# A change to a kernel

A Trainium2 kernel in Tile. Each change is traced through the code before it is run; then its result is given, and at the end why.

## The inputs

From the reference program:

~~~python
D_MODEL = 1024
BATCH = 1
SEQ = 1024
DEPTH = 1
CHUNK = 64
EPS = 1e-6
GLA_HEADS = 4
GLA_DK = 128
GLA_DV = 128
GLA_LOWRANK = 16
GLA_TAU = 16.0
GLA_QK = GLA_HEADS * GLA_DK
GLA_V = GLA_HEADS * GLA_DV
SGU_GROUPS = 4
SGU_GROUP_DIM = 128
SGU_BLOCK = 128
SGU_W = SGU_GROUPS * SGU_GROUP_DIM
PEER_HEADS = 8
PEER_DKEY = 256
PEER_NKEYS = 128
PEER_TOPK = 16
PEER_EXPERTS = PEER_NKEYS * PEER_NKEYS
PEER_TOKEN_BLOCK = 128
IN_COLS = (GLA_QK, GLA_QK, GLA_V, GLA_V, GLA_LOWRANK, SGU_W, SGU_W, D_MODEL, D_MODEL)
IN_WIDTH = sum(IN_COLS)
kernel_name = "hybrid_gla_sgu_peer_block"
_drawn_inputs = setup_inputs
def setup_inputs(seed: int = 0) -> dict:
    key = jax.random.key(seed)
    ks = jax.random.split(key, 24)
    f32 = jnp.float32
    L, D = DEPTH, D_MODEL
    nrm = lambda k, shape, scale: jax.random.normal(k, shape, f32) * scale
    return {
        "x": jax.random.normal(ks[0], (BATCH, SEQ, D), f32),
        "norm1_g": 1.0 + nrm(ks[1], (L, D), 0.02),
        "w_in": nrm(ks[2], (L, D, IN_WIDTH), D ** -0.5),
        "w_gate_up": nrm(ks[3], (L, GLA_LOWRANK, GLA_QK), GLA_LOWRANK ** -0.5),
        "b_gate": 1.0 + nrm(ks[4], (L, GLA_QK), 0.1),
        "gla_norm_g": 1.0 + nrm(ks[5], (L, GLA_V), 0.02),
        "sgu_ln_g": 1.0 + nrm(ks[6], (L, SGU_W), 0.02),
        "sgu_ln_b": nrm(ks[7], (L, SGU_W), 0.02),
        "sgu_w": nrm(ks[8], (L, SGU_GROUPS, SGU_BLOCK, SGU_BLOCK), 0.5 * SGU_BLOCK ** -0.5),
        "sgu_b": 1.0 + nrm(ks[9], (L, SGU_GROUPS, SGU_BLOCK), 0.02),
        "w_branch_a": nrm(ks[10], (L, GLA_V, D), GLA_V ** -0.5),
        "w_branch_b": nrm(ks[11], (L, SGU_W, D), SGU_W ** -0.5),
        "w_out": nrm(ks[12], (L, D, D), D ** -0.5),
        "norm2_g": 1.0 + nrm(ks[13], (L, D), 0.02),
        "peer_wq": nrm(ks[14], (L, D, PEER_HEADS * PEER_DKEY), D ** -0.5),
        "peer_k1": nrm(ks[15], (L, PEER_NKEYS, PEER_DKEY // 2), (PEER_DKEY // 2) ** -0.5),
        "peer_k2": nrm(ks[16], (L, PEER_NKEYS, PEER_DKEY // 2), (PEER_DKEY // 2) ** -0.5),
        "peer_u": nrm(ks[17], (L, PEER_EXPERTS, D), D ** -0.5),
        "peer_v": nrm(ks[18], (L, PEER_EXPERTS, D), PEER_HEADS ** -0.5),
        "final_g": 1.0 + nrm(ks[19], (D,), 0.02),
    }
def setup_inputs(seed=0):
    import zlib
    import numpy as np
    out = dict(_drawn_inputs(seed))
    spreads = {}
    factors = {'gla_norm_g': 64.664,
     'sgu_ln_g': 140.776,
     'sgu_ln_b': 138.804,
     'sgu_b': 65.345,
     'final_g': 22.737,
     'norm2_g': 20.09}
    for name, (base, spread) in spreads.items():
        noise = np.random.default_rng([zlib.crc32(name.encode()), seed]).standard_normal(out[name].shape)
        drawn = base * np.exp(spread * noise) if base else spread * noise
        out[name] = __import__('jax').numpy.asarray(drawn.astype(out[name].dtype))
    for name, factor in factors.items():
        out[name] = (out[name] * factor).astype(out[name].dtype)
    return out
~~~

## The kernel

This version passes the check below. Parts that the changes do not touch are left out, as marked.

~~~python
from contextlib import ExitStack
import concourse.bass as bass
import concourse.tile as tile
from concourse.ap import dram_disjoint_views
from concourse import mybir
from concourse.masks import make_identity
from concourse._compat import with_exitstack
F32 = mybir.dt.float32
F32R = mybir.dt.float32r
BF16 = mybir.dt.bfloat16
I32 = mybir.dt.int32
U32 = mybir.dt.uint32
AF = mybir.ActivationFunctionType
ALU = mybir.AluOpType
AX = mybir.AxisListType
SYNC = mybir.DependencyInfo(mybir.DependencyClass.Sync, mybir.DependencyReason.DATA)
NOSYNC = mybir.DependencyInfo(mybir.DependencyClass.NoSync, mybir.DependencyReason.DATA)
PSUM = bass.MemoryType.PSUM
DRAM = bass.MemoryType.DRAM
P = 128
T = 1024
D = 1024
DC = D // P
NBLK = T // P
EPS = 1e-6
HEADS = 8
TOPK = 16
HK = HEADS * TOPK
NEG = -3.0e38
GROUPS = ("ddd", "dd", "ggg")
HEAD = 38
GSTART = 12
RATE_U0 = .7
SPREAD = 2
GI = 3
GVB = 6
GUB = 3
WZB = 2
ARB = 2
GB_ = 3
RAWB = 3
UAHEAD = 2
VAHEAD = 3
ROWV = 1
RATE_TOPK = 0.9
WRB = 3
RATE_SCAT = 2.5
RATE_ZERO = 0.4
RATE_GATHER = 0.75
RECTS = ((0, 1, 16), (1, 3, 8), (4, 4, 4), (8, 8, 1))
NCAND = sum(na * nb for _, na, nb in RECTS)
CH_SV, CH_K, CH_V, CH_R, CH_SU, CH_Q, CH_GA, CH_GB = 0, 4, 8, 12, 16, 20, 24, 32
@with_exitstack
def block_kernel(ctx: ExitStack, tc: tile.TileContext, a, out):
    nc = tc.nc
    kinds = "".join(GROUPS)
    DB = [b for b in range(NBLK) if kinds[b] == "d"]
    GB = [b for b in range(NBLK) if kinds[b] == "g"]
    NB = len(DB)
    TB = NB * P
    const = ctx.enter_context(tc.tile_pool(name="const", bufs=1))
    keep = ctx.enter_context(tc.tile_pool(name="keep", bufs=1))
    dram = ctx.enter_context(tc.tile_pool(name="dram", bufs=1, space=DRAM))
    pmm = ctx.enter_context(tc.tile_pool(name="pmm", bufs=4, space=PSUM))
    fx0 = ctx.enter_context(ExitStack())
    pools = {"sm": fx0.enter_context(tc.tile_pool(name="psm", bufs=4, space=PSUM))}
    fr = fx0.enter_context(tc.tile_pool(name="fr", bufs=1))
    tkx = ctx.enter_context(ExitStack())
    kd = tkx.enter_context(tc.tile_pool(name="kd", bufs=1, side="right"))
    tk = tkx.enter_context(tc.tile_pool(name="tk", bufs=1, side="right"))
    ident = const.tile([P, P], F32, name="ident")
    make_identity(nc, ident)
    iota_f = const.tile([P, TOPK], F32, name="iota_f")
    nc.gpsimd.iota(iota_f, pattern=[[1, TOPK]], base=0, channel_multiplier=0,
                   allow_small_or_imprecise_dtypes=True)
    h_d = [dram.tile([P, D], F32, name=f"h_d{b}") for b in range(NBLK)]
    n2_d = [dram.tile([P, D], F32, name=f"n2_d{b}") for b in range(NBLK)]
    s_d = [dram.tile([P, 2 * HEADS, P], F32, name=f"s_d{b}") for b in range(NBLK)]
    idx_f, gate = {}, {}
    for b in range(NBLK):
        idx_f[b] = (fr if b in DB else keep).tile([P, HK], F32, name=f"idx_f{b}")
        gate[b] = (kd if b in DB else keep).tile([P, HK], F32, name=f"gate{b}")
    g_d = {b: dram.tile([P * P, P], F32, name=f"g_d{b}") for b in DB}
    g_v = {b: dram_disjoint_views(g_d[b], TOPK) for b in DB}
    col = const.tile([P, 1], F32, name="col")
    nc.gpsimd.iota(col, pattern=[[0, 1]], base=0, channel_multiplier=1, allow_small_or_imprecise_dtypes=True)
    ZW = 256
    zero = fr.tile([P, ZW], F32, name="zero")
    nc.vector.memset(zero, 0.0)
    state0 = fr.tile([P, 4, P], F32, name="state", tag="state", bufs=2)
    nc.vector.memset(state0, 0.0)
    S = {"state": state0}
    last = {}
    def paced(ins):
        if "pe" in last:
            tc.add_manual_dep(ins.ins, last["pe"].name, SYNC, reason="pace")
        return ins.ins
    def queued(ins, engine):
        if engine in last:
            tc.add_manual_dep(ins.ins, last[engine].name, NOSYNC, reason="pace")
    def mm_ps(name):
        t = pmm.tile([P, 512], F32, name=name, tag="mm")
        return t
    def sm_ps(name):
        t = pools["sm"].tile([P, 512], F32, name=name, tag="sm")
        return t
    def rstd_of(pool, ss, scale, n, name):
        v = pool.tile([P, n], F32, name=name + "v", tag=name + "v", bufs=2)
        nc.vector.tensor_scalar(v, ss, scale, EPS, op0=ALU.mult, op1=ALU.add)
        i = pool.tile([P, n], I32, name=name + "i", tag=name + "i", bufs=2)
        nc.vector.tensor_scalar(i, v.bitcast(I32), 1, None, op0=ALU.arith_shift_right)
        r = pool.tile([P, n], F32, name=name + "r", tag=name + "r", bufs=2)
        nc.vector.tensor_scalar(r.bitcast(I32), i, -1.0, float(0x5f3759df), op0=ALU.mult, op1=ALU.add)
        q = pool.tile([P, n], F32, name=name + "q", tag=name + "q", bufs=2)
        for _ in range(3):
            nc.vector.tensor_tensor(q, r, r, op=ALU.mult)
            nc.vector.scalar_tensor_tensor(q, q, -0.5, v, op0=ALU.mult, op1=ALU.mult)
            nc.vector.scalar_tensor_tensor(r, q, 1.5, r, op0=ALU.add, op1=ALU.mult)
        return r
    def square_half(pool, ss, x, half, junk):
        nc.scalar.activation(junk, x[:, half * 512:(half + 1) * 512], AF.Square, accum_out=ss[:, half:half + 1])
    def ss_tile(pool, name):
        return pool.tile([P, 2], F32, name=name + "ss", tag=name + "ss", bufs=3)
    def rstd_rows(pool, ss, name):
        s1 = pool.tile([P, 1], F32, name=name + "s1", tag=name + "s1", bufs=2)
        nc.vector.tensor_tensor(s1, ss[:, 0:1], ss[:, 1:2], op=ALU.add)
        return rstd_of(pool, s1, 1.0 / D, 1, name)
    def scale_rows(o, x, r, g):
        for half in range(2):
            hs = slice(half * 512, (half + 1) * 512)
            nc.vector.scalar_tensor_tensor(o[:, hs], x[:, hs], r, g[:, hs], op0=ALU.mult, op1=ALU.mult)
    def transpose_split(src, hi, lo, nch):
        for c0 in range(0, nch, 4):
            ps = sm_ps("tp")
            for c in range(4):
                nc.tensor.transpose(ps[:, c * P:(c + 1) * P], src[:, (c0 + c) * P:(c0 + c + 1) * P], ident)
            pv = ps.rearrange("p (c t) -> p c t", c=4)
            nc.scalar.activation(hi[:, c0:c0 + 4, :], pv, AF.Copy)
            nc.vector.tensor_tensor(lo[:, c0:c0 + 4, :], pv, hi[:, c0:c0 + 4, :].bitcast(F32), op=ALU.subtract)
    kT = const.tile([P, 2, P], F32, name="kT")
    wgb = fr.tile([17, 512], F32, name="wgb")
    wga = wgb
    mask = fr.tile([P, P], F32, name="mask")
    nc.gpsimd.iota(mask, pattern=[[-1, P]], base=0, channel_multiplier=1,
                   allow_small_or_imprecise_dtypes=True)
    nc.vector.tensor_scalar(mask, mask, 0.0, None, op0=ALU.is_gt)
    nc.vector.memset(mask[64:128, 0:64], 0.0)
    ind = fr.tile([P, 2], F32, name="ind")
    nc.vector.memset(ind, 0.0)
    nc.vector.memset(ind[0:64, 0:1], 1.0)
    nc.vector.memset(ind[64:128, 1:2], 1.0)
    def bcast_row(pool, src, n, name, tag=None, bufs=1):
        t = pool.tile([P, n], F32, name=name, tag=tag or name, bufs=bufs)
        nc.sync.dma_start(t, src.to_broadcast([P, n]))
        return t
    wal = fr.tile([P, DC, 16], F32, name="wal")
    wsp = fr.tile([P, 4, P], F32, name="wsp")
    lnT = fr.tile([P, 2, 4], F32, name="lnT")
    sgb = fr.tile([P, 512], F32, name="sgb")
    gout = fr.tile([P, 512], F32, name="gout")
    def load_constants():
# ... lines 162 to 168 left out
        ones = fr.tile([P, P], F32, name="ones")
# ... lines 170 to 178 left out
    def front_all(groups, pump, after_group):
        TGM = max(len(g) for g in groups) * P
        fx = ExitStack()
        fp = fx.enter_context(tc.tile_pool(name="fp", bufs=1))
        wp = fx.enter_context(tc.tile_pool(name="wp", bufs=2))
        wk = fx.enter_context(tc.tile_pool(name="wk", bufs=2))
        def load_w(src, c0, n):
            hi = wp.tile([P, DC, n * P], F32R, name="whi", tag="whi")
            lo = wp.tile([P, DC, n * P], F32R, name="wlo", tag="wlo")
            for j in range(n):
                raw = wp.tile([P, DC, P], F32, name="wraw", tag="wraw", bufs=WRB)
                nc.sync.dma_start(raw, src[c0 + j])
                sl = slice(j * P, (j + 1) * P)
                nc.scalar.activation(hi[:, :, sl], raw, AF.Copy)
                nc.vector.tensor_tensor(lo[:, :, sl], raw, hi[:, :, sl].bitcast(F32), op=ALU.subtract)
            return hi, lo
        def mm3(ps, lh, ll, rh, rl, n, stop=True):
            for c in range(n):
                nc.tensor.matmul(ps, lh(c), rh(c), start=c == 0, stop=False)
                nc.tensor.matmul(ps, lh(c), rl(c), start=False, stop=False)
                mm = nc.tensor.matmul(ps, ll(c), rh(c), start=False, stop=stop and c == n - 1)
            last["pe"] = mm.ins
            pump(n * 3 * ps.shape[-1] / 2400.0)
        def pair(name, tag, n, TG):
            hi = fp.tile([P, n, TGM], F32R, name=name + "h", tag=tag + "h")
            lo = fp.tile([P, n, TGM], F32R, name=name + "l", tag=tag + "l")
            return hi[:, :, :TG], lo[:, :, :TG]
        def proj_nat(G, src, c0, evac, m):
            mh, ml = m
            for half in range(2):
                hi, lo = load_w(src, c0 + 2 * half, 2)
                for b in range(G["nb"]):
                    bl = slice(b * P, (b + 1) * P)
                    ps = mm_ps("pn")
                    mm3(ps[:, :256], lambda c: mh[:, c, bl], lambda c: ml[:, c, bl],
                        lambda c: hi[:, c, :], lambda c: lo[:, c, :], DC)
                    evac(b, slice(half * 256, (half + 1) * 256), ps[:, :256])
        def proj_tr(G, src, c0, n, evac, m):
            mh, ml = m
            TG = G["TG"]
            for c2 in range(0, n, 2):
                hi, lo = load_w(src, c0 + c2, 2)
                for j in range(2):
                    sl = slice(j * P, (j + 1) * P)
                    ps = mm_ps("pt")
                    mm3(ps[:, :TG], lambda c: hi[:, c, sl], lambda c: lo[:, c, sl],
                        lambda c: mh[:, c, :], lambda c: ml[:, c, :], DC)
                    evac(c2 + j, ps[:, :TG])
        def w5(name):
            t = wk.tile([P, 512], F32, name=name, tag="w5", bufs=4)
            return t
        def per_block(G, name, tag):
            return [fp.tile([P, 512], F32, name=name, tag=f"{tag}{b}") for b in range(G["nb"])]
        def sq():
            t = wk.tile([P, 512], F32, name="sq", tag="sq", bufs=1)
            return t
        def norm1_load(G):
            G["kv"] = []
            for b in range(G["nb"]):
                x = fp.tile([P, D], F32, name="kv", tag=f"kv{b}")
                t0 = (G["g0"] + b) * P
                nc.sync.dma_start(x, a["x"][t0:t0 + P, :])
                G["kv"].append(x)
                if b == 0:
                    G["g1"] = bcast_row(fp, a["g1"], D, "g1", "grow")
        def norm1_rows(G, b):
            x = G["kv"][b]
            ss = ss_tile(wk, "r1")
            for half in range(2):
                square_half(wk, ss, x, half, sq())
            scale_rows(x, x, rstd_rows(wk, ss, "r1"), G["g1"])
        def norm1_tr(G):
            G["n1"] = pair("n1", "nA", DC, G["TG"])
            for b in range(G["nb"]):
                bl = slice(b * P, (b + 1) * P)
                transpose_split(G["kv"][b], G["n1"][0][:, :, bl], G["n1"][1][:, :, bl], DC)
        def sv_proj(G):
            G["sv"] = per_block(G, "sv", "s")
            proj_nat(G, a["wt"], CH_SV, lambda b, sl, ps: nc.scalar.activation(
                G["sv"][b][:, sl], ps, AF.Gelu_apprx_tanh), G["n1"])
        def sgu_block(G, b):
            sv, su, (ybh, ybl) = G["sv"][b], G["su"], G["yb"]
            st = wk.tile([P, 6], F32, name="st", tag="st")
            nc.vector.bn_stats(st, sv)
            mv = wk.tile([P, 2], F32, name="mv", tag="mv")
            nc.vector.bn_aggr(mv, st)
            r = rstd_of(wk, mv[:, 1:2], 1.0, 1, "rv")
            vn = w5("vn")
            nc.vector.tensor_scalar(vn, sv, mv[:, 0:1], r, op0=ALU.subtract, op1=ALU.mult)
            ps = sm_ps("mix")
            t = w5("yb")
            for g in range(4):
                gs = slice(g * P, (g + 1) * P)
                nc.tensor.matmul(ps[:, gs], vn[:, gs], wsp[:, g, :], start=True, stop=True)
                nc.vector.scalar_tensor_tensor(t[:, gs], ps[:, gs], lnT[:, 0, g:g + 1], sgb[:, gs],
                                               op0=ALU.mult, op1=ALU.add)
            bl = slice(b * P, (b + 1) * P)
            yb = t.rearrange("p (g t) -> p g t", g=4)
            nc.vector.tensor_tensor(yb, yb, su[:, :, bl], op=ALU.mult)
            nc.scalar.activation(ybh[:, :, bl], yb, AF.Copy)
            nc.vector.tensor_tensor(ybl[:, :, bl], yb, ybh[:, :, bl].bitcast(F32), op=ALU.subtract)
        def decay_block(G, b):
            bl = slice(b * P, (b + 1) * P)
            zp = sm_ps("zp")
            nc.tensor.matmul(zp, G["alr"][:, bl], wga, start=True, stop=True)
            la = w5("la")
            nc.scalar.activation(la, zp, AF.Abs)
            nc.scalar.activation(la, la, AF.Exp, scale=-1.0)
            return zp, la
        def decay_ln(zp, la):
            nc.scalar.activation(la, la, AF.Ln, bias=1.0)
            nc.vector.scalar_tensor_tensor(la, zp, 0.0, la, op0=ALU.min, op1=ALU.subtract)
        def decay_rest(G, b, la):
            sp = sm_ps("sp")
            nc.tensor.matmul(sp, mask, la, start=True, stop=True)
            nc.scalar.activation(G["kd"][b], sp, AF.Exp, scale=1.0 / 16.0)
            tp = sm_ps("tot")
            for h in range(4):
                nc.tensor.matmul(tp[:, h * 2:h * 2 + 2], la[:, h * P:(h + 1) * P], ind, start=True, stop=True)
            dec = fp.tile([P, 8], F32, name="dec", tag=f"dec{b}")
            nc.scalar.activation(dec, tp[:, 0:8], AF.Exp, scale=1.0 / 16.0)
            G["dec"].append(dec)
        def state_block(G, b):
            kd, vv, dec = G["kd"][b], G["vv"][b], G["dec"][b]
            op = sm_ps("op")
            for ch in range(2):
                c64 = slice(ch * 64, ch * 64 + 64)
                kv = sm_ps("kv")
                for h in range(4):
                    nc.tensor.matmul(kv[:, h * P:(h + 1) * P], kd[c64, h * P:(h + 1) * P],
                                     vv[c64, h * P:(h + 1) * P], start=True, stop=True)
                new = fr.tile([P, 4, P], F32, name="state", tag="state", bufs=2)
                for h in range(4):
                    nc.vector.scalar_tensor_tensor(new[:, h, :], S["state"][:, h, :],
                                                   dec[:, h * 2 + ch:h * 2 + ch + 1],
                                                   kv[:, h * P:(h + 1) * P], op0=ALU.mult, op1=ALU.add)
                S["state"] = new
                for h in range(4):
                    nc.tensor.matmul(op[c64, h * P:(h + 1) * P],
                                     G["qT"][:, h, b * P + ch * 64:b * P + ch * 64 + 64], new[:, h, :],
                                     start=True, stop=True)
            ss = wk.tile([P, 4], F32, name="oss", tag="oss")
            on = vv
            for h in range(4):
                nc.scalar.activation(on[:, h * P:(h + 1) * P], op[:, h * P:(h + 1) * P], AF.Square,
                                     accum_out=ss[:, h:h + 1])
            r = rstd_of(wk, ss, 1.0 / P, 4, "ro")
            for h in range(4):
                hs = slice(h * P, (h + 1) * P)
                nc.scalar.activation(on[:, hs], op[:, hs], AF.Copy, scale=r[:, h:h + 1])
        def branches(G):
            TG, nb, n1 = G["TG"], G["nb"], G["n1"]
            su = fp.tile([P, 4, TGM], F32, name="su", tag="q")
            G["su"] = su[:, :, :TG]
            proj_tr(G, a["wt"], CH_SU, 4, lambda c, ps: nc.scalar.activation(
                G["su"][:, c, :], ps, AF.Gelu_apprx_tanh), n1)
            alr = fp.tile([17, TGM], F32, name="alr")
            nc.vector.memset(alr, 1.0)
            wah = wp.tile([P, DC, P], F32R, name="wah", tag="whi")
            wall = wp.tile([P, DC, P], F32R, name="wall", tag="wlo")
            nc.scalar.activation(wah, n1[0][:, :, 0:P].bitcast(F32), AF.Copy, scale=0.0)
            nc.scalar.activation(wall, n1[0][:, :, 0:P].bitcast(F32), AF.Copy, scale=0.0)
            nc.scalar.activation(wah[:, :, 0:16], wal, AF.Copy)
            nc.vector.tensor_tensor(wall[:, :, 0:16], wal, wah[:, :, 0:16].bitcast(F32), op=ALU.subtract)
            ps = mm_ps("pa")
            mm3(ps[:, :TG], lambda c: wah[:, c, :], lambda c: wall[:, c, :],
                lambda c: n1[0][:, c, :], lambda c: n1[1][:, c, :], DC)
            nc.scalar.activation(alr[0:16, :TG], ps[0:16, :TG], AF.Copy)
            G["alr"], G["dec"] = alr, []
            kv = [fp.tile([P, D], F32, name="kv", tag=f"kv{b}") for b in range(nb)]
            G["kd"] = [t[:, 0:512] for t in kv]
            G["vv"] = [t[:, 512:1024] for t in kv]
            G["yb"] = pair("yb", "yb", 4, TG)
            zl = [decay_block(G, b) for b in range(nb)]
            for zp, la in zl:
                decay_ln(zp, la)
            for b in range(nb):
                decay_rest(G, b, zl[b][1])
            for b in range(nb):
                sgu_block(G, b)
            proj_nat(G, a["wt"], CH_V, lambda b, sl, ps: nc.scalar.activation(G["vv"][b][:, sl], ps, AF.Copy), n1)
            proj_nat(G, a["wt"], CH_K, lambda b, sl, ps: nc.vector.tensor_tensor(
                G["kd"][b][:, sl], G["kd"][b][:, sl], ps, op=ALU.mult), n1)
            qT = fp.tile([P, 4, TGM], F32, name="qT", tag="q")
            G["qT"] = qT
            proj_tr(G, a["wt"], CH_Q, 4, lambda c, ps: nc.scalar.activation(
                qT[:, c, :TG], ps, AF.Copy, scale=float(P) ** -0.5), n1)
            for b in range(nb):
                state_block(G, b)
            G["rs"] = per_block(G, "rs", "s")
            def r_evac(b, sl, ps):
                th = wk.tile([P, 256], F32, name="th", tag="th")
                nc.scalar.activation(th, ps, AF.Tanh, scale=0.5)
                rs = G["rs"][b][:, sl]
                nc.vector.scalar_tensor_tensor(rs, th, 1.0, ps, op0=ALU.add, op1=ALU.mult)
                nc.vector.tensor_tensor(rs, rs, gout[:, sl], op=ALU.mult)
            proj_nat(G, a["wt"], CH_R, r_evac, n1)
            G["ya"] = pair("ya", "ya", 4, TG)
            for b in range(nb):
                bl = slice(b * P, (b + 1) * P)
                nc.vector.tensor_tensor(G["vv"][b], G["vv"][b], G["rs"][b], op=ALU.mult)
                transpose_split(G["vv"][b], G["ya"][0][:, :, bl], G["ya"][1][:, :, bl], 4)
        def merge(G, nxt):
            TG, nb, n1 = G["TG"], G["nb"], G["n1"]
            (yah, yal), (ybh, ybl) = G["ya"], G["yb"]
            mh, ml = pair("m", "nB", DC, TG)
            if nxt:
                norm1_load(nxt)
            for c2 in range(0, DC, 2):
                tgs = {}
                for br, base in ((0, CH_GA), (1, CH_GB)):
                    def g_evac(j, ps):
                        tg = wk.tile([P, TGM], F32, name="tg", tag="tg", bufs=6)
                        nc.scalar.activation(tg[:, :TG], ps, AF.Tanh, scale=0.5)
                        tgs[br, j] = tg[:, :TG]
                    proj_tr(G, a["wt"], base + c2, 2, g_evac, n1)
                wh, wl = load_w(a["wab"], c2, 2)
                for j in range(2):
                    sl = slice(j * P, (j + 1) * P)
                    for br, yh, yl in ((0, yah, yal), (1, ybh, ybl)):
                        pb = mm_ps("pb")
                        mm3(pb[:, :TG], lambda c: wh[:, br * 4 + c, sl], lambda c: wl[:, br * 4 + c, sl],
                            lambda c: yh[:, c, :], lambda c: yl[:, c, :], 4)
                        tg = tgs[br, j]
                        nc.vector.scalar_tensor_tensor(tg, tg, 1.0, pb[:, :TG], op0=ALU.add, op1=ALU.mult)
                    u0, u1 = tgs[0, j], tgs[1, j]
                    nc.vector.tensor_tensor(u0, u0, u1, op=ALU.add)
                    nc.scalar.activation(mh[:, c2 + j, :], u0, AF.Copy)
                    nc.vector.tensor_tensor(ml[:, c2 + j, :], u0, mh[:, c2 + j, :].bitcast(F32),
                                            op=ALU.subtract)
                if nxt and c2 < 2 * nxt["nb"]:
                    norm1_rows(nxt, c2 // 2)
            if nxt:
                norm1_tr(nxt)
            g2 = bcast_row(fp, a["g2"], D, "g2", "grow")
            ht = [fp.tile([P, D], F32, name="ht", tag=("yah", "yal", "ybh")[b]) for b in range(nb)]
            for b in range(nb):
                t0 = (G["g0"] + b) * P
                nc.sync.dma_start(ht[b], a["x"][t0:t0 + P, :])
            ss = [ss_tile(wk, "r2") for b in range(nb)]
            for q2 in range(2):
                def o_evac(b, sl, ps):
                    hs = ht[b][:, q2 * 512 + sl.start:q2 * 512 + sl.stop]
                    nc.vector.scalar_tensor_tensor(hs, ps, 0.5, hs, op0=ALU.mult, op1=ALU.add)
                    if sl.start:
                        square_half(wk, ss[b], ht[b], q2, sq())
                proj_nat(G, a["wo"], 4 * q2, o_evac, (mh, ml))
            for b in range(nb):
                nc.sync.dma_start(h_d[G["g0"] + b], ht[b])
                scale_rows(ht[b], ht[b], rstd_rows(wk, ss[b], "r2"), g2)
                nc.sync.dma_start(n2_d[G["g0"] + b], ht[b])
            if nxt:
                sv_proj(nxt)
            G["n2"] = pair("n2", "nB", DC, TG)
            for b in range(nb):
                bl = slice(b * P, (b + 1) * P)
                transpose_split(ht[b], G["n2"][0][:, :, bl], G["n2"][1][:, :, bl], DC)
        def queries(G):
            TG, nb = G["TG"], G["nb"]
            late = []
            def scores():
                c, qp = late.pop(0)
                sps = sm_ps("sps")
                for b in range(nb):
                    nc.tensor.matmul(sps[:, b * P:(b + 1) * P], qp[:, b * P:(b + 1) * P], kT[:, c % 2, :],
                                     start=True, stop=True)
                sc = wk.tile([P, TGM], F32, name="sc", tag="tg", bufs=6)
                nc.scalar.activation(sc[:, :TG], sps[:, :TG], AF.Copy)
                for b in range(nb):
                    nc.sync.dma_start(s_d[G["g0"] + b][:, c, :], sc[:, b * P:(b + 1) * P])
            def q_evac(c, ps):
                qp = wk.tile([P, TGM], F32, name="qp", tag="tg", bufs=6)
                nc.scalar.activation(qp[:, :TG], ps, AF.Copy)
                if late:
                    scores()
                late.append((c, qp))
            proj_tr(G, a["wq"], 0, 2 * HEADS, q_evac, G["n2"])
            scores()
        Gs, g0 = [], 0
        for ks in groups:
            Gs.append({"g0": g0, "nb": len(ks), "TG": len(ks) * P})
            g0 += len(ks)
        norm1_load(Gs[0])
        for b in range(Gs[0]["nb"]):
            norm1_rows(Gs[0], b)
        norm1_tr(Gs[0])
        sv_proj(Gs[0])
        load_constants()
        for n, G in enumerate(Gs):
            branches(G)
            merge(G, Gs[n + 1] if n + 1 < len(Gs) else None)
            queries(G)
            after_group(G)
        return fx
    def top16(v, ix, s):
        n = s.shape[-1]
        nc.vector.max(v[:, 0:8], s)
        nc.vector.max_index(ix[:, 0:8], v[:, 0:8], s)
        s2 = tk.tile([P, P], F32, name="s2")
        nc.vector.match_replace(out=s2[:, :n], in_to_replace=v[:, 0:8], in_values=s, imm_value=NEG)
        nc.vector.max(v[:, 8:16], s2[:, :n])
        nc.vector.max_index(ix[:, 8:16], v[:, 8:16], s2[:, :n])
    def topk_steps(b):
        vals = tk.tile([P, HK], F32, name="vals")
        pos = tk.tile([P, HK], U32, name="pos")
        ix = tk.tile([P, 2, HK], U32, name="ix")
        for h in range(HEADS):
            hs = slice(h * TOPK, (h + 1) * TOPK)
            s = tk.tile([P, 2, P], F32, name="s")
            nc.sync.dma_start(s, s_d[b][:, 2 * h:2 * h + 2, :])
            v = tk.tile([P, 2, TOPK], F32, name="v")
            for half in range(2):
                top16(v[:, half, :], ix[:, half, hs], s[:, half, :])
            cd = tk.tile([P, NCAND], F32, name="cd")
# ... lines 493 to 503 left out
        xi = tk.tile([P, 2, HK], BF16, name="xi")
# ... lines 505 to 508 left out
        ab = tk.tile([P, 2, HK], F32, name="ab")
# ... lines 510 to 513 left out
        y = tk.tile([P, HK], F32, name="y")
        z = tk.tile([P, HK], F32, name="z")
# ... lines 516 to 523 left out
        for h0 in range(0, HEADS, nh):
            hk = slice(h0 * TOPK, (h0 + nh) * TOPK)
            for half in range(2):
                eq = tk.tile([P, nh, TOPK, TOPK], BF16, name="eq")
# ... lines 528 to 541 left out
        sm = tk.tile([P, HEADS], F32, name="sm")
        nc.vector.tensor_reduce(sm, g, axis=AX.X, op=ALU.add)
        rc = tk.tile([P, HEADS], F32, name="rc")
# ... lines 545 to 547 left out
    def zero_fill():
        for b in DB:
            gv = g_d[b].rearrange("(p r) t -> p (r t)", p=P)
            for q in range(16):
                n = P * P // 16
                paced(nc.sync.dma_start(gv[:, q * n:(q + 1) * n].rearrange("p (r e) -> p r e", e=ZW),
                                        zero.unsqueeze(1).to_broadcast([P, n // ZW, ZW])))
                yield 1.5
    def scatter_steps(b, sx):
        before = []
        for h in range(HEADS):
            adds = []
            for k in range(TOPK):
# ... lines 561 to 564 left out
                if k == 0:
                    for x in before:
                        tc.add_manual_dep(add, x.name, SYNC, reason="adds of the head before")
                else:
                    tc.add_manual_dep(add, adds[0].name, NOSYNC, reason="behind the first add of the head")
                adds.append(add)
                yield 1.12
            before = adds
    def finish(pool, b, x, fg, junk):
        ss = ss_tile(pool, "rf")
        for half in range(2):
            square_half(pool, ss, x, half, junk[:, half * 512:(half + 1) * 512])
        scale_rows(x, x, rstd_rows(pool, ss, "rf"), fg)
        nc.sync.dma_start(out[b * P:(b + 1) * P, :], x)
    def gather_steps(gat):
        ws, iTs, iis, wz = {}, {}, {}, []
        def start_v():
            gv = pools["gatv"]
            for r in range(WZB):
                wz.append(gv.tile([P, 4, 64], F32, name=f"wz{r}"))
                nc.vector.memset(wz[r], 0.0)
            for b in GB:
                tp = sm_ps("wtp")
                nc.tensor.transpose(tp[:, 0:P], idx_f[b], ident)
                iTs[b] = gv.tile([P, P], I32, name=f"iT{b}")
                nc.scalar.activation(iTs[b], tp[:, 0:P], AF.Copy)
            pools["fg"] = bcast_row(gv, a["gf"], D, "fg")
        def u_steps(b):
            ii = gat.tile([P, HK], I32, name="ii", bufs=2)
            nc.vector.tensor_copy(ii, idx_f[b])
            n2 = gat.tile([P, D], F32, name="gn2")
            nc.sync.dma_start(n2, n2_d[b])
            hv = gat.tile([P, HK], F32, name="hv", bufs=2)
            us = []
            def dot():
                u, k = us.pop(0)
                queued(nc.vector.scalar_tensor_tensor(u, u, 1.0, n2, op0=ALU.mult, op1=ALU.mult,
                                                      accum_out=hv[:, k:k + 1]), "dve")
            iis[b] = ii
            for k in range(HK):
                u = gat.tile([P, D], F32, name="gu", bufs=GUB)
# ... lines 606 to 611 left out
            def rest():
                while us:
                    dot()
                w = gat.tile([P, HK], F32, name="w")
                nc.scalar.activation(w, hv, AF.Gelu_apprx_tanh)
                nc.vector.tensor_tensor(w, w, gate[b], op=ALU.mult)
                if b in GB[len(GB) - ROWV:]:
                    ws[b] = w
                    return
                tp = sm_ps("wtp")
                nc.tensor.transpose(tp[:, 0:P], w, ident)
                wT = gat.tile([P, 32, 4], F32, name="wT", bufs=2)
# ... lines 624 to 627 left out
        def v_rows(b):
            ws[b]()
            w = ws[b]
            acc = gat.tile([P, D], F32, name="racc", tag="gu", bufs=GUB)
            nc.sync.dma_start(acc, h_d[b])
            vs = []
            def add():
                v, k = vs.pop(0)
                queued(nc.vector.scalar_tensor_tensor(acc, v, w[:, k:k + 1], acc, op0=ALU.mult, op1=ALU.add), "dve")
            for k in range(HK):
                v = pools["gatv"].tile([P, D], F32, name="gv", bufs=GVB)
# ... lines 639 to 646 left out
            finish(gat, b, acc, pools["fg"], pools["gatv"].tile([P, D], F32, name="gv", bufs=GVB))
            yield 0
        def v_steps(b):
            acc = pools["gv"].tile([P, 2, 512], F32, name="gacc")
            def weights(r):
                if r == 0:
                    ws[b]()
                z = wz[r % WZB]
                queued(nc.scalar.activation(z[:, :, 31:32], ws[b][:, r, :].unsqueeze(2), AF.Copy), "act")
            def products(r, vs):
                z = wz[r % WZB]
                for dh in range(2):
                    for g in range(4):
                        queued(nc.tensor.matmul(acc[32 * g:32 * g + 32, dh, :], z[:, g, 31 - r:63 - r],
                                                vs[g][:, dh * 512:(dh + 1) * 512], start=r == 0, stop=r == 31,
                                                tile_position=(0, 32 * g)), "pe")
            prev = None
            for r in range(32):
                vs = []
                for g in range(4):
                    if g == 2:
                        weights(r)
                    v = pools["gatv"].tile([P, D], F32, name="gv", bufs=GVB)
# ... lines 670 to 679 left out
            res = gat.tile([P, D], F32, name="gres", tag="gu", bufs=GUB)
# ... lines 681 to 690 left out
        for n, b in enumerate(GB):
            its = [v_rows(b) if b in GB[len(GB) - ROWV:] else v_steps(b)] + [u_steps(c) for c in GB[n + 1:n + 2]]
            while its:
                for it in list(its):
# ... lines 695 to 699 left out
    class Queue:
        def __init__(self, rate, turns=False):
            self.its, self.rate, self.credit, self.turns = [], rate, 0.0, turns
            queues.append(self)
        def run(self, us):
            self.credit = min(self.credit, 0.0) + us * self.rate if not self.its else self.credit + us * self.rate
            while self.its and self.credit > 0:
                c = next(self.its[0], None)
                if c is None:
                    self.its.pop(0)
                else:
                    self.credit -= c
                    if self.turns:
                        self.its.append(self.its.pop(0))
    def pump(us):
        for q in queues:
            q.run(us)
    def drain():
        while any(q.its for q in queues):
            pump(10.0)
    def dense(pump, start_u, start_v):
        TP = TB // 2 if TB > 512 else TB
        NP = TB // TP
        with tc.tile_pool(name="dn", bufs=1) as dn:
            nh = dn.tile([P, DC, TB], F32R, name="dnh")
            nl = dn.tile([P, DC, TB], F32R, name="dnl")
            acc = [dn.tile([P, D], F32, name=f"dacc{b}") for b in range(NB)]
            for bb in range(NB):
                tag, bufs = (("raw", RAWB), ("vh", GI))[bb // RAWB]
                n2 = dn.tile([P, D], F32, name="dn2", tag=tag, bufs=bufs)
# ... lines 730 to 732 left out
            def split(dst, src):
                n = 2 if dst == "u" else GI
                hi = dn.tile([P, D], F32R, name=dst + "h", tag=dst + "h", bufs=n)
                lo = dn.tile([P, D], F32R, name=dst + "l", tag=dst + "l", bufs=n)
                raw = dn.tile([P, D], F32, name="raw", bufs=RAWB)
                last["load"] = nc.sync.dma_start(raw, src).ins
                nc.scalar.activation(hi, raw, AF.Copy)
                nc.vector.tensor_tensor(lo, raw, hi.bitcast(F32), op=ALU.subtract)
                return hi, lo
            a_d = [dram.tile([P, TB], F32, name=f"a_d{i}") for i in range(HEAD)]
            def h_phase(i):
                uh, ul = split("u", a["ut"][i])
                A = dn.tile([P, TB], F32, name="A", bufs=2)
                for p in range(NP):
# ... lines 747 to 755 left out
                    last["act"] = nc.scalar.activation(A[:, ts_], ps[:, :TP], AF.Gelu_apprx_tanh).ins
                return A
            def gated(n, i, A):
                G = dn.tile([P, NB, P], F32, name="G", bufs=GB_)
                for s in range(NB):
                    ld = nc.sync.dma_start(G[:, s], g_d[DB[s]][i * P:(i + 1) * P, :])
                    if n < 2:
                        tc.add_manual_dep(ld.ins, last["load"].name, NOSYNC, reason="behind the loads that need no gates")
                ah = dn.tile([P, TB], F32R, name="ah", bufs=GI + 1)
                al = dn.tile([P, TB], F32R, name="al", bufs=GI + 1)
                nc.vector.tensor_tensor(A, A, G.rearrange("p s t -> p (s t)"), op=ALU.mult)
                last["act"] = nc.scalar.activation(ah, A, AF.Copy).ins
                nc.vector.tensor_tensor(al, A, ah.bitcast(F32), op=ALU.subtract)
                return ah, al
            def v_phase(group, done=lambda b: None):
                for b in range(NB):
# ... lines 772 to 800 left out
            for n, i in enumerate(order):
                if i < HEAD:
                    A = dn.tile([P, TB], F32, name="Ar", bufs=ARB)
                    nc.sync.dma_start(A, a_d[i])
                else:
                    A = h_phase(i)
# ... lines 807 to 814 left out
            v_phase(prev, lambda b: finish(dn, DB[b], acc[b], fg,
                                           dn.tile([P, D], F32, name="fj", tag="raw", bufs=RAWB)))
    def topk_then_scatter(bs):
        for b in bs:
            yield from topk_steps(b)
            sx = kd.tile([P, HK], I32, name="sx", tag="sx", bufs=NB)
            nc.vector.tensor_scalar(sx, idx_f[b], float(P), col, op0=ALU.mult, op1=ALU.add)
            q_scat.its.append(scatter_steps(b, sx))
    q_topk, q_scat, q_gat = Queue(RATE_TOPK), Queue(RATE_SCAT, turns=True), Queue(RATE_GATHER)
    topk_done = set()
    def topk_only(b):
        yield from topk_steps(b)
        topk_done.add(b)
    def after_group(G):
        bs = range(G["g0"], G["g0"] + G["nb"])
        q_topk.its.append(topk_then_scatter([b for b in bs if b in DB]))
        q_topk.its.extend(topk_only(b) for b in bs if b in GB)
    q_zero = Queue(RATE_ZERO)
    q_zero.its.append(zero_fill())
    fx = front_all(GROUPS, pump, after_group)
    fx.close()
    fx0.close()
    with tc.tile_pool(name="psm2", bufs=2, space=PSUM) as psm, \
            tc.tile_pool(name="pgv", bufs=1, space=PSUM) as pgv:
        pools["sm"], pools["gv"] = psm, pgv
        q_topk.rate, q_gat.rate = 1.0, RATE_U0
        gat = ctx.enter_context(tc.tile_pool(name="gat", bufs=1))
        def start_u():
            while GB[0] not in topk_done:
                q_topk.run(3.0)
            q_gat.its.append(gather_steps(gat))
        def start_v():
            while q_topk.its:
                q_topk.run(10.0)
            tkx.close()
            pools["gatv"] = ctx.enter_context(tc.tile_pool(name="gatv", bufs=1, side="right"))
# ... lines 851 to 853 left out
def layouts(i):
    import numpy as np
    def c(x):
        return np.ascontiguousarray(x)
    def chunks(w):
        n = w.shape[1] // P
        return c(w.reshape(DC, P, n, P).transpose(2, 1, 0, 3))
    r = {k: np.asarray(v) for k, v in i.items()}
    w = r["w_in"][0]
# ... lines 863 to 865 left out
    u = r["peer_u"][0]
    return {
        "x": c(r["x"][0]),
        "wt": wt,
# ... lines 870 to 886 left out
def kernel(**inputs):
# ... lines 888 to 891 left out
    for name, x in layouts(inputs).items():
        arrays["in_" + name] = x
        args[name] = nc.dram_tensor("in_" + name, x.shape, mybir.dt.from_np(x.dtype), kind="ExternalInput").ap()
    y = nc.dram_tensor("out_y", (T, D), F32, kind="ExternalOutput").ap()
    with tile.TileContext(nc, schedule_with_timeline_sim=True) as tc:
        block_kernel(tc, args, y)
    r = run_bass_kernel_spmd(nc, [arrays], core_ids=[0])
    return r.results[0]["out_y"].reshape(1, T, D)
~~~

## The check

Each version is built for the chip and then run in the instruction-level simulator with its race detector on. The run must end, and the outputs must be finite and agree with the reference within bounds. A version can fail by a data race, a semaphore race, a deadlock, NaN or inf, wrong values, a read of memory that it has not written, or a refusal by the build. The simulator fills memory that was never written with NaN and refuses most reads of bytes that still belong to an earlier tile. Tile gives a tile its slot at its first write; tiles of one tag take their slots in the order in which the code first writes them, while other ready work may be reordered; a deadlock over slots is found when the kernel is built.

## Change 1, to the kernel above

~~~diff
--- before.py
+++ after.py
@@ -27,7 +27,7 @@
 TOPK = 16
 HK = HEADS * TOPK
 NEG = -3.0e38
-GROUPS = ("ddd", "dd", "ggg")
+GROUPS = ("dddd", "dggg")
 HEAD = 38
 GSTART = 12
 RATE_U0 = .7
@@ -44,6 +44,7 @@
 ROWV = 1
 RATE_TOPK = 0.9
 WRB = 3
+TGB = 5
 RATE_SCAT = 2.5
 RATE_ZERO = 0.4
 RATE_GATHER = 0.75
@@ -84,7 +85,7 @@
     g_v = {b: dram_disjoint_views(g_d[b], TOPK) for b in DB}
     col = const.tile([P, 1], F32, name="col")
     nc.gpsimd.iota(col, pattern=[[0, 1]], base=0, channel_multiplier=1, allow_small_or_imprecise_dtypes=True)
-    ZW = 256
+    ZW = 128
     zero = fr.tile([P, ZW], F32, name="zero")
     nc.vector.memset(zero, 0.0)
     state0 = fr.tile([P, 4, P], F32, name="state", tag="state", bufs=2)
@@ -105,13 +106,13 @@
         t = pools["sm"].tile([P, 512], F32, name=name, tag="sm")
         return t
     def rstd_of(pool, ss, scale, n, name):
-        v = pool.tile([P, n], F32, name=name + "v", tag=name + "v", bufs=2)
+        v = pool.tile([P, n], F32, name=name + "v", tag="nv", bufs=2)
         nc.vector.tensor_scalar(v, ss, scale, EPS, op0=ALU.mult, op1=ALU.add)
-        i = pool.tile([P, n], I32, name=name + "i", tag=name + "i", bufs=2)
+        i = pool.tile([P, n], I32, name=name + "i", tag="ni", bufs=2)
         nc.vector.tensor_scalar(i, v.bitcast(I32), 1, None, op0=ALU.arith_shift_right)
-        r = pool.tile([P, n], F32, name=name + "r", tag=name + "r", bufs=2)
+        r = pool.tile([P, n], F32, name=name + "r", tag="nr", bufs=4)
         nc.vector.tensor_scalar(r.bitcast(I32), i, -1.0, float(0x5f3759df), op0=ALU.mult, op1=ALU.add)
-        q = pool.tile([P, n], F32, name=name + "q", tag=name + "q", bufs=2)
+        q = pool.tile([P, n], F32, name=name + "q", tag="nq", bufs=2)
         for _ in range(3):
             nc.vector.tensor_tensor(q, r, r, op=ALU.mult)
             nc.vector.scalar_tensor_tensor(q, q, -0.5, v, op0=ALU.mult, op1=ALU.mult)
@@ -120,7 +121,7 @@
     def square_half(pool, ss, x, half, junk):
         nc.scalar.activation(junk, x[:, half * 512:(half + 1) * 512], AF.Square, accum_out=ss[:, half:half + 1])
     def ss_tile(pool, name):
-        return pool.tile([P, 2], F32, name=name + "ss", tag=name + "ss", bufs=3)
+        return pool.tile([P, 2], F32, name=name + "ss", tag=name + "ss", bufs=4)
     def rstd_rows(pool, ss, name):
         s1 = pool.tile([P, 1], F32, name=name + "s1", tag=name + "s1", bufs=2)
         nc.vector.tensor_tensor(s1, ss[:, 0:1], ss[:, 1:2], op=ALU.add)
@@ -224,18 +225,17 @@
                     mm3(ps[:, :TG], lambda c: hi[:, c, sl], lambda c: lo[:, c, sl],
                         lambda c: mh[:, c, :], lambda c: ml[:, c, :], DC)
                     evac(c2 + j, ps[:, :TG])
-        def w5(name):
-            t = wk.tile([P, 512], F32, name=name, tag="w5", bufs=4)
-            return t
         def per_block(G, name, tag):
-            return [fp.tile([P, 512], F32, name=name, tag=f"{tag}{b}") for b in range(G["nb"])]
+            pairs = [fp.tile([P, 2, 512], F32, name=name, tag=f"{tag}{b}") for b in range(0, G["nb"], 2)]
+            return [pairs[b // 2][:, b % 2, :] for b in range(G["nb"])]
         def sq():
-            t = wk.tile([P, 512], F32, name="sq", tag="sq", bufs=1)
+            t = wk.tile([P, 512], BF16, name="sq", tag="sq", bufs=1)
             return t
         def norm1_load(G):
             G["kv"] = []
+            xq = fp.tile([P, 2, D], F32, name="xq", tag="q")
             for b in range(G["nb"]):
-                x = fp.tile([P, D], F32, name="kv", tag=f"kv{b}")
+                x = xq[:, b, :] if b < 2 else fp.tile([P, D], F32, name="xs", tag=f"s{2 * b - 4}")
                 t0 = (G["g0"] + b) * P
                 nc.sync.dma_start(x, a["x"][t0:t0 + P, :])
                 G["kv"].append(x)
@@ -263,10 +263,10 @@
             mv = wk.tile([P, 2], F32, name="mv", tag="mv")
             nc.vector.bn_aggr(mv, st)
             r = rstd_of(wk, mv[:, 1:2], 1.0, 1, "rv")
-            vn = w5("vn")
+            vn = G["scr"][:, 4 + b % 2, :]
             nc.vector.tensor_scalar(vn, sv, mv[:, 0:1], r, op0=ALU.subtract, op1=ALU.mult)
             ps = sm_ps("mix")
-            t = w5("yb")
+            t = G["scr"][:, 6 + b % 2, :]
             for g in range(4):
                 gs = slice(g * P, (g + 1) * P)
                 nc.tensor.matmul(ps[:, gs], vn[:, gs], wsp[:, g, :], start=True, stop=True)
@@ -281,7 +281,7 @@
             bl = slice(b * P, (b + 1) * P)
             zp = sm_ps("zp")
             nc.tensor.matmul(zp, G["alr"][:, bl], wga, start=True, stop=True)
-            la = w5("la")
+            la = G["scr"][:, b, :]
             nc.scalar.activation(la, zp, AF.Abs)
             nc.scalar.activation(la, la, AF.Exp, scale=-1.0)
             return zp, la
@@ -345,7 +345,9 @@
                 lambda c: n1[0][:, c, :], lambda c: n1[1][:, c, :], DC)
             nc.scalar.activation(alr[0:16, :TG], ps[0:16, :TG], AF.Copy)
             G["alr"], G["dec"] = alr, []
-            kv = [fp.tile([P, D], F32, name="kv", tag=f"kv{b}") for b in range(nb)]
+            kvt = fp.tile([P, nb, D], F32, name="kv", tag="nBh")
+            kv = [kvt[:, b, :] for b in range(nb)]
+            G["scr"] = fp.tile([P, 8, 512], F32, name="scr", tag="nBl")
             G["kd"] = [t[:, 0:512] for t in kv]
             G["vv"] = [t[:, 512:1024] for t in kv]
             G["yb"] = pair("yb", "yb", 4, TG)
@@ -367,7 +369,7 @@
                 state_block(G, b)
             G["rs"] = per_block(G, "rs", "s")
             def r_evac(b, sl, ps):
-                th = wk.tile([P, 256], F32, name="th", tag="th")
+                th = G["scr"][:, b, sl]
                 nc.scalar.activation(th, ps, AF.Tanh, scale=0.5)
                 rs = G["rs"][b][:, sl]
                 nc.vector.scalar_tensor_tensor(rs, th, 1.0, ps, op0=ALU.add, op1=ALU.mult)
@@ -388,7 +390,7 @@
                 tgs = {}
                 for br, base in ((0, CH_GA), (1, CH_GB)):
                     def g_evac(j, ps):
-                        tg = wk.tile([P, TGM], F32, name="tg", tag="tg", bufs=6)
+                        tg = wk.tile([P, TGM], F32, name="tg", tag="tg", bufs=TGB)
                         nc.scalar.activation(tg[:, :TG], ps, AF.Tanh, scale=0.5)
                         tgs[br, j] = tg[:, :TG]
                     proj_tr(G, a["wt"], base + c2, 2, g_evac, n1)
@@ -411,7 +413,7 @@
             if nxt:
                 norm1_tr(nxt)
             g2 = bcast_row(fp, a["g2"], D, "g2", "grow")
-            ht = [fp.tile([P, D], F32, name="ht", tag=("yah", "yal", "ybh")[b]) for b in range(nb)]
+            ht = [fp.tile([P, D], F32, name="ht", tag=("yah", "yal", "ybh", "ybl")[b]) for b in range(nb)]
             for b in range(nb):
                 t0 = (G["g0"] + b) * P
                 nc.sync.dma_start(ht[b], a["x"][t0:t0 + P, :])
@@ -442,12 +444,12 @@
                 for b in range(nb):
                     nc.tensor.matmul(sps[:, b * P:(b + 1) * P], qp[:, b * P:(b + 1) * P], kT[:, c % 2, :],
                                      start=True, stop=True)
-                sc = wk.tile([P, TGM], F32, name="sc", tag="tg", bufs=6)
+                sc = wk.tile([P, TGM], F32, name="sc", tag="tg", bufs=TGB)
                 nc.scalar.activation(sc[:, :TG], sps[:, :TG], AF.Copy)
                 for b in range(nb):
                     nc.sync.dma_start(s_d[G["g0"] + b][:, c, :], sc[:, b * P:(b + 1) * P])
             def q_evac(c, ps):
-                qp = wk.tile([P, TGM], F32, name="qp", tag="tg", bufs=6)
+                qp = wk.tile([P, TGM], F32, name="qp", tag="tg", bufs=TGB)
                 nc.scalar.activation(qp[:, :TG], ps, AF.Copy)
                 if late:
                     scores()
~~~

### Trace

1. The diff in order.
- `GROUPS` becomes `("dddd", "dggg")`: two groups of nb=4, TG=TGM=512. `DB` stays [0..4] and `GB` stays [5,6,7].
- `TGB=5` replaces 6 for tag "tg". `ZW` goes from 256 to 128.
- `rstd_of` shares tags nv/ni/nr/nq across names, with nr at 4 buffers. `ss_tile` goes from 3 to 4.
- `w5` is removed. `per_block` packs pairs into tags s0 and s2. `sq` becomes BF16.
- `norm1_load` puts x into tag "q" (b<2) and into s0/s2 (b=2,3).
- vn, yb, la and th become slices of `scr` (tag nBl). `kv` becomes `kvt` (tag nBh).
- `ht` gains tag ybl for b=3.

2. Shapes at 512 columns. `mm_ps` gives [P,512] F32, 2 KiB, one bank, and the Trainium skill limits a matmul output to one bank of 512 fp32. `ps[:, :TG]` fills it exactly. `sps[:, b*P:(b+1)*P]` for b=3 ends at 512. PSUM is 4 mm + 4 sm = 8 banks, as before.

3. Can `zl = [decay_block(G, b) for b in range(nb)]` exhaust "sm"? Four zp tiles take all four slots. The next code is `decay_ln(zp, la)` for each, which allocates no sm tile and ends each zp. `decay_rest` asks for sp only afterwards. No pump runs between, since none of these calls mm3. The slots come free.

4. `scr` is [P,8,512]. la uses rows 0..3, vn rows 4,5,4,5, t rows 6,7,6,7. For b=2, vn overwrites row 4 after the b=0 mix matmuls have read it; both accesses are to one tile, so Tile orders them. `th = G["scr"][:, b, sl]` reuses la rows after `decay_rest`. Every read is of bytes written just before under the same slice.

5. Tag nBh/nBl over time: kvt/scr, then m, then n2, then the next group's kvt/scr. Last use of kvt is `transpose_split(G["vv"][b], ...)` at the end of branches; m is first written in merge. n2 follows the o_evac matmuls on m; the next kvt follows queries. Sizes: 4*1024*4 = 16 KiB against 8*512*4 = 16 KiB. No tile needs its successor.

6. Tag q: xq (8 KiB), su, qT, next xq. norm1_tr reads xq before su is written; qT ends in `state_block`, before `norm1_load(nxt)`. Tags s0/s2: xs, sv, rs, next xs, next sv. rs ends at `tensor_tensor(G["vv"][b], G["vv"][b], G["rs"][b])`. `norm1_tr(nxt)` reads xs before `sv_proj(nxt)` writes. `c2 < 2 * nxt["nb"]` with c2=0,2,4,6 covers rows 0..3.

7. "tg" with 5: merge holds four (two branches, j=0,1); queries hold qp(c-1), qp(c), sc. Enough. Four `r2` ss tiles live together fit bufs=4. ybl, like ybh, is dead after the last pb of merge, so ht[3] follows it. Each r is consumed by its `scale_rows`, `tensor_scalar` or activation before a fifth is needed.

8. BF16 `sq`: only the discarded elementwise output narrows. `accum_out=ss` is F32, and the Trainium skill says the accumulator adds the fp32 results. With ZW=128, n=1024 gives 8 repeats, exact.

9. Space. fp per partition grows: nA and nB 48 to 64 KiB, ya/yb 24 to 32, kv -12, s 6 to 8, q 6 to 8, alr 1.5 to 2: +16.5 KiB. wk loses w5 8, th 2, sq 1 and gains tg 1, about -10.7 KiB with small tiles. zero loses 0.5 KiB. Net is about +5.3 KiB. Printed pools come to roughly 206 KiB against about 208, but `nh` sits in a left-out line, so the total cannot be formed; it is tight.

10. Regrouping also moves work in time. When does the top-k of block 4 run? `after_group(G)` for the last group appends `topk_then_scatter([4])` and then `topk_only` for 5, 6, 7. It is called after `queries(G)`, the last pumping call; after it `front_all` does `return fx`. The next lines are `fx.close()` and `fx0.close()`. There is no drain between them.

11. Which memory does that top-k use? `idx_f[b] = (fr if b in DB else keep).tile(...)`: block 4 is in DB, so `idx_f[4]` lies in fr, and fr was entered on fx0. Its gate and sx lie in kd, on tkx, which closes only in `start_v`. Only idx_f is exposed.

12. Who first touches `idx_f[4]`? The generator starts after fx0.close(), at the latest in `start_u`: `while GB[0] not in topk_done: q_topk.run(3.0)`. The writes inside `topk_steps` are in left-out lines, but the printed `nc.vector.tensor_scalar(sx, idx_f[b], float(P), col, ...)` reads it there in any case. The read is after the pool's end on every pump rate, since the item does not exist earlier.

13. Did the earlier grouping meet this? With "ggg" last, blocks 3 and 4 were queued before the `branches`, `merge` and `queries` of group 2, which pumped them; blocks queued last were all in `keep`. So "dggg" is what breaks the lifetime.

14. Could a printed line keep the bytes? `gat` and then `dn` are opened after fx0.close() and may take the space fr gave back; gathers and dense tiles (dn2, accumulators) run alongside. Nothing printed moves `idx_f[4]` to kd or keep. Its first write, and hence its slot, comes after the pool is gone. The result is either a refusal of the late use by the builder, or an access to bytes that belong to other tiles.

15. Blocks 0..3 have one group of pumping, about 369 us at 0.9, to finish; top-k yields are left out, so whether they too overrun is open. zero_fill needs 120 of credit against roughly 738*0.4 = 295, so `zero` is read in time.

16. Weighing: the slot rotations of steps 3 to 8 hold. The certain fault is the use of `idx_f[4]` after `fx0.close()`, ahead of the possible lack of space in step 9. The forecast is failure by access to memory the tile no longer owns; a build refusal is the next likeliest form.

Verdict before the run: it reads memory that it has not written, or goes out of bounds (chance of passing: 17 in 100).

### Result

The version passed the check.

## Why change 1 passed

A near version deadlocked:

~~~text
DeadlockException: Deadlock detected!
Tile g2_9261 (needed by I-9262, InstDMACopy from kernel.py::155) is waiting for a slot of tag 'grow' of pool 'fp' (bufs=1); all of that tag's slots are held by g2_3046.
Tile r2ss_3059 (needed by I-3301, InstActivation from kernel.py::122) is waiting for a slot of tag 'r2ss' (without tag= or offset=, a tile's tag is its name) of pool 'wk' (bufs=3); all of that tag's slots are held by r2ss_3056, r2ss_3057, r2ss_3058.
Tile mv_5147 (needed by I-5148, InstBNStatsAggregate from kernel.py::264) is waiting for a slot of tag 'mv' (without tag= or offset=, a tile's tag is its name) of pool 'wk' (bufs=2); all of that tag's slots are held by mv_5081, mv_5114.
[cut]
~~~

From that version to this one:

~~~diff
--- before.py
+++ after.py
@@ -122,5 +122,5 @@
         nc.scalar.activation(junk, x[:, half * 512:(half + 1) * 512], AF.Square, accum_out=ss[:, half:half + 1])
     def ss_tile(pool, name):
-        return pool.tile([P, 2], F32, name=name + "ss", tag=name + "ss", bufs=3)
+        return pool.tile([P, 2], F32, name=name + "ss", tag=name + "ss", bufs=4)
     def rstd_rows(pool, ss, name):
         s1 = pool.tile([P, 1], F32, name=name + "s1", tag=name + "s1", bufs=2)
~~~

`GROUPS = ("dddd", "dggg")` gives each group `nb` of 4. In `merge`, `ss = [ss_tile(wk, "r2") for b in range(nb)]` makes four tiles of one tag. Under `for q2 in range(2)`, the first `proj_nat` writes half 0 of all four through `square_half`. None is finished until `rstd_rows(wk, ss[b], "r2")` reads both halves, after the second `proj_nat`. All four are therefore live together, and `bufs=4` in `ss_tile` gives each a slot.

The near version differs only in `bufs=3`. Its message names the result: `r2ss_3059`, needed by the activation I-3301, waits while `r2ss_3056`, `r2ss_3057` and `r2ss_3058` hold every slot. Those three cannot end, because the second halves of their rows are written after the first half of the fourth: each `square_half` also first writes a new `sq` tile, and that tag, with one slot, is written in code order, so the later squares stay behind I-3301. The waits of `g2_9261` on `g2_3046` and of `mv_5147` are likely consequences: `g2` is read by the `scale_rows` calls that follow the blocked sums.

The deciding rule is in the check above and in the message: tiles of one tag take slots in code order, and a full tag makes the next first write wait. The kernel before the change had at most three blocks in a group, so three slots sufficed there. The deadlock is found while building, so no program reaches a chip.

The trace in hindsight. Step 7 met the real risk and closed it: "Four `r2` ss tiles live together fit bufs=4."

Steps 13, 14 and 16 went wrong. They took `fx0.close()` as the end of the bytes of `idx_f[4]`, and step 16 called the fault certain. Steps 11 and 12 read the code rightly: `idx_f[4]` lies in `fr`, and its use comes after that close. No printed line says that closing a pool ends a tile whose accesses are still to come; a tile's release depends on all its accessors. The passing version has this late use, and the run did not refuse it. Why it is safe is likely that release rule; the message does not show it. In code order the use also comes before the gathers: `q_topk`, made without `turns`, finishes one item before the next, so `while GB[0] not in topk_done` makes sure that the `idx_f[4]` work of block 4 is finished before `q_gat.its.append(gather_steps(gat))`.

Step 15 miscounts: 369 us leaves out the 5.12 us `alr` product, so two groups pump about 748 us, and blocks 0 to 3 get about 353 us, since `sv_proj(nxt)` ran before `after_group`.

To carry over. When a regrouping raises the blocks per group, count the tiles of each tag that are written before the first of them gets its last read, and compare with `bufs`. Do not call a use after a pool's close certain to fail without a rule that says so.
